# A change to a kernel

A Trainium2 kernel in Tile. Each change is traced through the code before it is run; then its result is given, and at the end why.

## The inputs

From the reference program:

~~~python
D_MODEL = 2048
BATCH = 1
SEQ = 256
DEPTH = 2
GLA_HEADS = 8
GLA_DK = 64
GLA_DV = 128
GLA_GATE_RANK = 16
GLA_GATE_NORM = 16.0
MOBA_HEADS = 8
MOBA_HEAD_DIM = 128
MOBA_BLOCK = 256
MOBA_TOPK = 3
MOBA_Q_CHUNK = 64
GDN_HEADS = 8
GDN_HEAD_DIM = 128
GDN_CONV = 4
S5_CHANNELS = 1024
S5_GROUP_CH = 16
S5_GROUPS = S5_CHANNELS // S5_GROUP_CH
S5_STATE = 64
LIN_CHUNK = 64
D_FF = 5632
FFN_CONV = 3
DEEPNORM_ALPHA = (2 * DEPTH) ** 0.25
DEEPNORM_BETA = (8 * DEPTH) ** -0.25
N_EVEN = (DEPTH + 1) // 2
N_ODD = DEPTH // 2
EVEN_SIZES = (GLA_HEADS * GLA_DK, GLA_HEADS * GLA_DK, GLA_HEADS * GLA_DV, GLA_GATE_RANK, GLA_HEADS * GLA_DV,
              MOBA_HEADS * MOBA_HEAD_DIM, MOBA_HEADS * MOBA_HEAD_DIM, MOBA_HEADS * MOBA_HEAD_DIM)
ODD_SIZES = (3 * GDN_HEADS * GDN_HEAD_DIM, GDN_HEADS * GDN_HEAD_DIM, GDN_HEADS, GDN_HEADS, S5_CHANNELS)
EVEN_IN = sum(EVEN_SIZES)
ODD_IN = sum(ODD_SIZES)
EVEN_OUT = GLA_HEADS * GLA_DV + MOBA_HEADS * MOBA_HEAD_DIM
~~~

The reference program's inputs, by name, type and shape:

~~~text
x: float32 [1, 256, 2048]
even_w_in: float32 [1, 2048, 6160]
gla_w_gate2: float32 [1, 16, 512]
gla_b_gate: float32 [1, 512]
gla_norm_g: float32 [1, 128]
even_w_out: float32 [1, 2048, 2048]
odd_w_in: float32 [1, 2048, 5136]
gdn_conv_w: float32 [1, 4, 3072]
gdn_a_log: float32 [1, 8]
gdn_dt_bias: float32 [1, 8]
gdn_norm_g: float32 [1, 128]
s5_a_re: float32 [1, 64, 64]
s5_a_im: float32 [1, 64, 64]
s5_b_re: float32 [1, 64, 64, 16]
s5_b_im: float32 [1, 64, 64, 16]
s5_c_re: float32 [1, 64, 16, 64]
s5_c_im: float32 [1, 64, 16, 64]
s5_d: float32 [1, 64, 16]
s5_log_step: float32 [1, 64]
s5_glu_w: float32 [1, 1024, 1024]
s5_glu_b: float32 [1, 1024]
odd_w_out: float32 [1, 2048, 2048]
ln_mix_g: float32 [2, 2048]
ln_mix_b: float32 [2, 2048]
ffn_w_up: float32 [2, 2048, 11264]
ffn_conv_w: float32 [2, 3, 11264]
ffn_w_down: float32 [2, 5632, 2048]
ln_ffn_g: float32 [2, 2048]
ln_ffn_b: float32 [2, 2048]
~~~

## The kernel

This version passes the check below. Parts that the changes do not touch are left out, as marked.

~~~python
import math
from contextlib import ExitStack, contextmanager
import concourse.bass as bass
import concourse.tile as tile
from concourse import mybir
F32 = mybir.dt.float32
F32R = mybir.dt.float32r
AF = mybir.ActivationFunctionType
ALU = mybir.AluOpType
AX = mybir.AxisListType
PSUM = bass.MemoryType.PSUM
DRAM = bass.MemoryType.DRAM
P = 128
T = 256
D = 2048
KT = D // P
DFF = 5632
NFF = DFF // 512
ALPHA = 4.0 ** 0.25
GQ, GK, GV, GR, MQ, MK, MV = 0, 512, 1024, 2064, 3088, 4112, 5136
ZC, BC, UC = 3072, 4096, 4112
BIG = 1.0e30
NW = 14
NG = 2
STEPS = 36
ALL = slice(None)
def consts():
# ... lines 28 to 30 left out
    parts = [
        ("ident", (j == c)),
        ("ones", np.ones((P, P))),
        ("col", np.tile(np.array([[1e-6, 1.0, -0.5, 0.0]]), (P, 1))),
        ("m16", (j % 16 == np.arange(16)[None, :])),
    ]
    even = [
        ("gmask", ((j <= c) & (j // 64 == c // 64))),
        ("scanm", np.tile((np.arange(64) != 0)[None, :], (P, 1))),
# ... lines 40 to 56 left out
    def __init__(self, tc, eng):
        self.tc, self.eng = tc, eng
    def __getattr__(self, name):
        f = getattr(self.eng, name)
        return lambda *a, **k: self.tc.keep_in_program_order(f(*a, **k))
class Build:
    def __init__(self, ctx, tc, I, O, cols):
        self.tc, self.nc, self.I, self.O = tc, tc.nc, I, O
        self.cols = cols
        nc = self.nc
        self.pe = nc.tensor
        ctx.enter_context(nc.allow_non_contiguous_dma(reason="strided weight blocks"))
        pool = lambda n, b, **k: ctx.enter_context(tc.tile_pool(name=n, bufs=b, **k))
# ... lines 70 to 74 left out
        self.W = self.cp.tile([P, NW, 2, 512], F32, name="W")
# ... lines 76 to 78 left out
        self.Xd = self.drp.tile([T, D], F32, name="Xd")
        self.XHt = [self.cp.tile([P, 2, 8, P], F32R, name=f"XH{k}") for k in range(2)]
        self.XLt = [self.cp.tile([P, 2, 8, P], F32R, name=f"XL{k}") for k in range(2)]
        ncst = sum(w for _, w in cols[0].values())
        cst = self.cp.tile([P, ncst], F32, name="cst")
# ... lines 84 to 87 left out
        self.eps6, self.one, self.mhalf = (col[:, k:k + 1] for k in range(3))
    def xh(self, t, k, n=None):
        return self.XHt[k // 8][:, t, k % 8, :] if n is None else self.XHt[k // 8][:, t, k % 8:k % 8 + n, :]
    def xl(self, t, k, n=None):
        return self.XLt[k // 8][:, t, k % 8, :] if n is None else self.XLt[k // 8][:, t, k % 8:k % 8 + n, :]
    def ps(self):
        return self.psp.tile([P, 512], F32, name="ps")
    def acc(self):
        return self.accp.tile([P, 512], F32, name="acc")
    def phase_consts(self, name, which):
        n = sum(w for _, w in self.cols[which].values())
        t = self.wk.tile([P, n], F32, name="cph")
        self.tc.keep_in_program_order(self.nc.sync.dma_start(t, self.I[name]))
        return {k: t[:, o:o + w] for k, (o, w) in self.cols[which].items()}
    def load_w(self, src, r0, c0, n, pre=None, lo_eng=None, ordered=False):
        nc = self.nc
        raw = self.rawp.tile([P, 4, 512], F32, name="raw")[:, :, :n]
# ... lines 105 to 110 left out
        for k0 in range(0, 4, NG):
            hi = self.hip.tile([P, NG, 512], F32R, name="hi")[:, :, :n]
            lo = self.lop.tile([P, NG, 512], F32R, name="lo")[:, :, :n]
# ... lines 114 to 122 left out
    def proj_a(self, src, c0, epi, n=512, nkt=KT, hooks=()):
        accs = [self.acc() for _ in range((n // P + 1) // 2)]
        for kg in range(nkt // 4):
            w = self.load_w(src, kg * 512, c0, n)
            if kg < len(hooks):
                for f in hooks[kg]:
                    f()
            self.group_a(accs, w, kg, n // P, nkt)
        epi(accs)
    def proj_first(self, src, c0, epi):
        accs = [[self.acc() for _ in range(2)] for _ in range(2)]
        for kg in range(KT // 4):
            if kg:
                self.load_x(4 * kg, 4)
            for ci in range(2):
                w = self.load_w(src, kg * 512, c0 + ci * 512, 512, pre=None if kg or ci else self.load_x, ordered=True)
                self.group_a(accs[ci], w, kg, 4, KT)
        for ci in range(2):
            epi(ci, accs[ci])
    def group_a(self, accs, w, kg, nct, nkt):
        for k in range(4):
            self.step_a(accs, w, kg * 4 + k, nct, nkt)
    def step_a(self, accs, w, kt, nct, nkt):
        xh, xl = self.xh(ALL, kt), self.xl(ALL, kt)
        for ct in range(nct):
            a = accs[ct // 2][:, (ct % 2) * T:(ct % 2) * T + T]
            wh, wl = (x[:, ct * P:ct * P + P] for x in w(kt % 4))
            self.pe.matmul(a, wh, xh, start=kt == 0 and ct % 2 == 0, stop=False, skip_group_check=True)
            self.pe.matmul(a, wh, xl, start=False, stop=False, skip_group_check=True)
            self.pe.matmul(a, wl, xh, start=False, stop=kt == nkt - 1, skip_group_check=True)
    def dense_a(self, src, c0, epi, nkt=KT):
        accs = [self.acc() for _ in range(2)]
        for kt in range(nkt):
            if kt % 4 == 0:
                w = self.load_w(src, kt * P, c0, 512)
            self.step_a(accs, w, kt, 4, nkt)
            if kt == nkt - 1:
                epi(accs)
            yield
    def dense_b(self, src, ks, c0, epi):
        accs = [self.acc() for _ in range(2)]
        n = 4 * len(ks)
        for kt in range(n):
# ... lines 166 to 169 left out
            for t in range(2):
                xh, xl = self.xh(t, k), self.xl(t, k)
                self.pe.matmul(accs[t], xh, wh, start=kt == 0, stop=False)
                self.pe.matmul(accs[t], xh, wl, start=False, stop=False)
                self.pe.matmul(accs[t], xl, wh, start=False, stop=kt == n - 1)
            if kt == n - 1:
                for t in range(2):
                    epi(t, accs[t])
            yield
    def proj_bt(self, src, c0, epi, buf, n=512, skip=0, side=None, tok_outer=True):
# ... lines 180 to 182 left out
        def ev(t, a):
            if t == 0:
                accs.extend(self.ps() for _ in range(nct // 2))
            if side:
                side(t, a[:, :skip])
            nc.scalar.copy(buf[:, t, :n - skip], a[:, skip:])
            for ct in range(nct):
                nc.tensor.transpose(accs[ct // 2][:, (ct % 2) * T + t * P:(ct % 2) * T + t * P + P],
                                    buf[:, t, ct * P:ct * P + P], self.ident)
        engs = [nc.vector] + [None] * 3 if tok_outer else None
        self.proj_b(src, 0, KT, c0, n, self.xlhs(0), ev, tok_outer=tok_outer, engs=engs)
        epi(accs)
    def proj_b(self, src, r0, nkt, c0, n, lhs, epi, tok_outer=False, engs=None):
        nc = self.nc
        accs = [self.acc() for _ in range(2)]
        W = {}
        def mms(kt, tok, part):
            wh, wl = W[kt // 4](kt % 4)
            xh, xl = lhs(kt, tok)
            a = accs[tok][:, :n]
            if part != 1:
                nc.tensor.matmul(a, xh, wh, start=kt == 0, stop=False)
                nc.tensor.matmul(a, xh, wl, start=False, stop=False)
            if part != 0:
                nc.tensor.matmul(a, xl, wh, start=False, stop=kt == nkt - 1)
        if engs:
            order = [(k, t, h) for t in (0, 1) for h in (0, 1) for k in range(nkt)]
# ... lines 210 to 221 left out
    def xlhs(self, kt0):
        return lambda kt, t: (self.xh(t, kt0 + kt), self.xl(t, kt0 + kt))
    def proj_halves(self, jobs):
        nc = self.nc
        held = [{} for _ in jobs]
        for t in range(2):
            for (src, r0, nkt, c0, lhs, epi), W in zip(jobs, held):
                a = self.acc()
                for k in range(nkt):
# ... lines 231 to 233 left out
                    xh, xl = lhs(k, t)
                    nc.tensor.matmul(a, xh, wh, start=k == 0, stop=False)
                    nc.tensor.matmul(a, xh, wl, start=False, stop=False)
                    nc.tensor.matmul(a, xl, wh, start=False, stop=k == nkt - 1)
                epi(t, a)
    def out_epi(self, cc, first, last):
        nc = self.nc
        def epi(t, a):
            z = self.X[cc][:, t, :]
            if first:
                nc.vector.scalar_tensor_tensor(z, z, ALPHA, a, op0=ALU.mult, op1=ALU.add)
            else:
                nc.vector.tensor_tensor(z, z, a, op=ALU.add)
            if last:
                if cc == 0:
                    self.st[t] = self.sm.tile([P, 4, 6], F32, name="st")
                nc.vector.bn_stats(self.st[t][:, cc, :], z)
                if cc == 3:
                    last(t)
        return epi
    def out_add(self, src, r0, nkt, lhs, first, last, ccs=range(4)):
        held = [cc for cc in ccs if last and cc >= 2]
        for cc in ccs:
            if cc not in held:
                self.proj_b(src, r0, nkt, cc * 512, 512, lhs, self.out_epi(cc, first, last))
        if held:
            self.proj_halves([(src, r0, nkt, cc * 512, lhs, self.out_epi(cc, first, last)) for cc in held])
    def ln_params(self, gsrc, bsrc, l, slots):
        self.gb = []
        for cc in range(4):
            w = self.w4(slots[cc])
            sl = slice(cc * 512, cc * 512 + 512)
            self.nc.sync.dma_start(w[:, 0], gsrc[l, sl].partition_broadcast(P))
            self.nc.sync.dma_start(w[:, 1], bsrc[l, sl].partition_broadcast(P))
            self.gb.append((w[:, 0], w[:, 1]))
    def layer_norm(self, t, final=False, spill=False):
        nc = self.nc
        mv = self.sm.tile([P, 2], F32, name="mv")
        nc.vector.bn_aggr(mv, self.st[t])
        rs = self.sm.tile([P, 1], F32, name="rs")
        nc.vector.tensor_scalar(rs, mv[:, 1:2], 1e-5, None, op0=ALU.add)
        nc.gpsimd.tensor_tensor(rs, rs, self.mhalf, op=ALU.pow)
        for cc in range(4):
            nc.vector.scalar_tensor_tensor(self.X[cc][:, t, :], self.X[cc][:, t, :], mv[:, 0:1], self.gb[cc][0],
                                           op0=ALU.subtract, op1=ALU.mult)
        for cc in range(4):
            sl = slice(cc * 512, cc * 512 + 512)
            b = self.gb[cc][1]
            z = self.X[cc][:, t, :]
            nc.vector.scalar_tensor_tensor(z, z, rs, b, op0=ALU.mult, op1=ALU.add)
            if final:
                nc.sync.dma_start(self.O["out"][t * P:t * P + P, sl], z)
                continue
            if spill:
                nc.sync.dma_start(self.Xd[t * P:t * P + P, sl], z)
            ps = self.ps()
            for q in range(4):
                nc.tensor.transpose(ps[:, q * P:q * P + P], z[:, q * P:q * P + P], self.ident)
            h = self.xh(t, cc * 4, 4)
            p4 = ps.rearrange("p (k c) -> p k c", k=4)
            nc.scalar.activation(h, p4, AF.Copy)
            nc.vector.tensor_tensor(self.xl(t, cc * 4, 4), p4, h.bitcast(F32), op=ALU.subtract)
    def reload_x(self, src):
        self.X = [self.w4(k) for k in range(4)]
        for cc in range(4):
            self.nc.sync.dma_start(self.X[cc], src[:, cc * 512:cc * 512 + 512].rearrange("(t p) d -> p t d", p=P))
    def load_x(self, k, n):
        nc = self.nc
        raw = self.w4(k // 4).rearrange("p t (k c) -> p t k c", k=4)[:, :, k % 4:k % 4 + n]
        if k == 0:
            nc.scalar.dma_start(raw, self.I["xt"][:, :, k:k + n, :])
        else:
            self.tc.keep_in_program_order(nc.sync.dma_start(raw, self.I["xt"][:, :, k:k + n, :]))
        h = self.xh(ALL, k, n)
        nc.scalar.activation(h, raw, AF.Copy)
        nc.vector.tensor_tensor(self.xl(ALL, k, n), raw, h.bitcast(F32), op=ALU.subtract)
    def split_to(self, kt, raw):
        nc = self.nc
        h = self.xh(ALL, kt)
        r = raw.rearrange("p (t c) -> p t c", t=2)
        nc.scalar.activation(h, r, AF.Copy)
        nc.vector.tensor_tensor(self.xl(ALL, kt), r, h.bitcast(F32), op=ALU.subtract)
    def conv_ffn(self, l, final, bg=None):
        nc, I = self.nc, self.I
        cw = self.wk.tile([P, 88, 3], F32, name="fcw")
        nc.sync.dma_start(cw, I["fcw"][l])
        up, down = I["ffn_w_up"][l], I["ffn_w_down"][l]
        hs = {}
        def conv(accs, ct0, dst):
            for ct in range(4):
                a = accs[ct // 2][:, (ct % 2) * T:(ct % 2) * T + T]
                w = lambda k: cw[:, ct0 + ct, k:k + 1]
                o = dst[:, ct, :]
                nc.scalar.activation(o, a, AF.Identity, scale=w(2))
                nc.vector.scalar_tensor_tensor(o[:, 1:], a[:, :T - 1], w(1), o[:, 1:], op0=ALU.mult, op1=ALU.add)
                nc.vector.scalar_tensor_tensor(o[:, 2:], a[:, :T - 2], w(0), o[:, 2:], op0=ALU.mult, op1=ALU.add)
        def pair(p):
            gt = self.w4k(4 + p % 2)
            def eg(accs):
                conv(accs, p * 4, gt)
                nc.scalar.activation(gt, gt, AF.Silu)
            def ev(accs):
                vt = self.w4k(6 + p % 2)
                conv(accs, 44 + p * 4, vt)
                nc.vector.tensor_tensor(vt, vt, gt, op=ALU.mult)
                hh = self.wk.tile([P, 4, T], F32R, name="hh", bufs=2)
                hl = self.wk.tile([P, 4, T], F32R, name="hl", bufs=2)
                nc.scalar.activation(hh, vt, AF.Copy)
                nc.vector.tensor_tensor(hl, vt, hh.bitcast(F32), op=ALU.subtract)
                hs[p] = (hh, hl)
            if p == 0:
                self.proj_bt(up, 0, eg, self.w4(8))
            else:
                self.proj_a(up, p * 512, eg)
            self.proj_a(up, DFF + p * 512, ev)
        def down_part(ps, last=None):
            lhs = lambda kt, t: tuple(h[:, kt % 4, t * P:t * P + P] for h in hs[ps[kt // 4]])
            self.out_add(down, ps[0] * 512, 4 * len(ps), lhs, ps[0] == 0, last)
        for p in range(NFF):
            pair(p)
            if bg and p in bg:
                bg[p]()
            if 0 < p < NFF - 1:
                down_part([p - 1])
        self.ln_params(I["ln_ffn_g"], I["ln_ffn_b"], l, (9, 10, 11, 12))
        down_part([NFF - 2, NFF - 1], lambda t: self.layer_norm(t, final, not final))
    def rms_rows(self, po, dst, ng, o, sq, eps):
        nc = self.nc
        r = self.sm.tile([P, 4], F32, name="rms")
        for u in range(4):
            nc.scalar.activation(sq[:, u, :], po[:, u * P:u * P + P], AF.Square, accum_out=r[:, u:u + 1])
        nc.vector.scalar_tensor_tensor(r, r, 1.0 / P, eps, op0=ALU.mult, op1=ALU.add)
        nc.gpsimd.tensor_tensor(r, r, self.mhalf.to_broadcast([P, 4]), op=ALU.pow)
        nc.vector.tensor_tensor(o, po.rearrange("p (u c) -> p u c", u=4), r.unsqueeze(2).to_broadcast([P, 4, P]),
                                op=ALU.mult)
        yield
        yield
        pt = self.ps()
        for u in range(4):
            self.pe.transpose(pt[:, u * P:u * P + P], o[:, u, :], self.ident)
        nc.vector.scalar_tensor_tensor(dst, pt, ng, dst, op0=ALU.mult, op1=ALU.mult)
    def even_mixer(self):
        nc, I, wk, sm = self.nc, self.I, self.wk, self.sm
        w_in, w_out = I["even_w_in"], I["even_w_out"]
        sgr2 = [self.w4k(4), self.w4k(5)]
        sgr = lambda k, n=1: sgr2[k // 4][:, k % 4:k % 4 + n, :]
        gv = [self.w4(6 + t).rearrange("p a c -> p (a c)") for t in range(2)]
        glr = sm.tile([P, 2, 16], F32, name="glr")
        zz = wk.tile([P, 256], F32, name="zz")
        nc.vector.memset(zz, 0.0)
        warm = self.ps()
        for k in range(4):
            nc.tensor.matmul(warm[:, :T], zz[:, :P], zz, start=True, stop=True)
        def eg(ci, accs):
            for b in range(2):
                nc.scalar.activation(sgr(ci * 4 + b * 2, 2), accs[b].rearrange("p (k c) -> p k c", k=2), AF.Silu)
        self.proj_first(w_in, GR, eg)
        pin = self.tc.keep_in_program_order
        pin(nc.sync.dma_start(self.cst, I["cst"]))
        C = self.phase_consts("cev", 1)
        wg2 = wk.tile([16, 512], F32, name="wg2")
        pin(nc.sync.dma_start(wg2, I["wg2"]))
        gbt = sm.tile([P, 4], F32, name="gbt")
        pin(nc.sync.dma_start(gbt, I["glab"]))
        ng = sm.tile([P, 1], F32, name="ng")
        pin(nc.sync.dma_start(ng, I["glan"]))
        def evl(t, a):
            nc.scalar.copy(gv[t][:, 768:1024], a[:, :256])
            nc.vector.tensor_copy(glr[:, t, :], a[:, 256:272])
        self.proj_b(w_in, 0, KT, GV + 768, 272, self.xlhs(0), evl)
        glT = wk.tile([16, T], F32, name="glT")
        ps = self.ps()
        for t in range(2):
            nc.tensor.transpose(ps[:16, t * P:t * P + P], glr[:, t, :], self.ident)
        nc.vector.tensor_copy(glT, ps[:16, :T])
        pt = self.w4k(8)
        ab = self.w4k(9)
        for j in range(4):
            if j % 2 == 0:
                ps = self.ps()
            a = ps[:, (j % 2) * T:(j % 2) * T + T]
            nc.tensor.matmul(a, wg2[:, j * P:j * P + P], glT, start=True, stop=True)
            nc.scalar.activation(ab[:, j, :], a, AF.Abs, bias=gbt[:, j:j + 1])
            nc.vector.tensor_scalar(pt[:, j, :], a, gbt[:, j:j + 1], -1.0, op0=ALU.add, op1=ALU.mult)
        nc.scalar.activation(ab, ab, AF.Exp, scale=-1.0)
        nc.scalar.activation(ab, ab, AF.Ln, bias=self.one)
        nc.vector.scalar_tensor_tensor(pt, pt, 0.0, ab, op0=ALU.max, op1=ALU.add)
        msk = self.w4(10).rearrange("p a (b c) -> p (a b) c", c=64)
        nc.gpsimd.tensor_copy(msk, C["scanm"][:, None, :].to_broadcast([P, 16, 64]))
        cum = self.w4(11).rearrange("p a (b c) -> p (a b) c", c=64)
        nc.vector.tensor_tensor_scan(cum.rearrange("p a b -> p (a b)"), msk.rearrange("p a b -> p (a b)"),
                                     pt.rearrange("p j c -> p (j c)"), 0.0, op0=ALU.mult, op1=ALU.add)
        ec = self.w4(8).rearrange("p a (b c) -> p (a b) c", c=64)
        en = self.w4(10).rearrange("p a (b c) -> p (a b) c", c=64)
        ed = self.w4(9).rearrange("p a (b c) -> p (a b) c", c=64)
        nc.scalar.activation(ec, cum, AF.Exp, scale=-1.0 / 16)
        nc.scalar.activation(en, cum, AF.Exp, scale=1.0 / 16)
        nc.vector.tensor_tensor(ed, cum, cum[:, :, 63:64].to_broadcast([P, 16, 64]), op=ALU.subtract)
        nc.scalar.activation(ed, ed, AF.Exp, scale=1.0 / 16)
        dec = sm.tile([P, 16, 1], F32, name="dec")
        nc.vector.tensor_copy(dec, ec[:, :, 63:64])
        ec, en, ed = (x.rearrange("p (j n) c -> p j (n c)", n=4) for x in (ec, en, ed))
        def ev0(t, a):
            nc.scalar.copy(gv[t][:, 0:512], a)
        self.proj_b(w_in, 0, KT, GV, 512, self.xlhs(0), ev0)
        def ev1(t, a):
            nc.scalar.copy(gv[t][:, 512:768], a)
        self.proj_b(w_in, 0, KT, GV + 512, 256, self.xlhs(0), ev1)
        def eq(accs):
            for b in range(2):
                s = ec[:, 2 * b:2 * b + 2, :].rearrange("p j c -> p (j c)")
                nc.vector.scalar_tensor_tensor(s, accs[b], 0.125, s, op0=ALU.mult, op1=ALU.mult)
        self.proj_a(w_in, GQ, eq)
        qe = ec
        def ek(accs):
            for b in range(2):
                for e in (ed, en):
                    s = e[:, 2 * b:2 * b + 2, :].rearrange("p j c -> p (j c)")
                    nc.vector.tensor_tensor(s, accs[b], s, op=ALU.mult)
        self.proj_a(w_in, GK, ek)
        ke, kd = en, ed
        kdT = self.w4(12)
        for t in range(2):
            ps = self.ps()
            for j in range(4):
                nc.tensor.transpose(ps[:, j * P:j * P + P], kd[:, j, t * P:t * P + P], self.ident)
            nc.scalar.copy(kdT[:, t, :], ps)
        gm = C["gmask"][:, None, :].to_broadcast([P, 4, P])
        at = {}
        for t in range(2):
            at2 = self.w4(13 + t).rearrange("p a (j c) -> p a j c", j=4)
            for o in (0, 64):
                ps = self.ps()
                for j in range(4):
                    nc.tensor.matmul(ps[:, j * P:j * P + P], ke[o:o + 64, j, t * P:t * P + P],
                                     qe[o:o + 64, j, t * P:t * P + P], start=True, stop=True)
                a = at2[:, o // 64]
                nc.vector.tensor_tensor(a, ps.rearrange("p (k c) -> p k c", k=4), gm, op=ALU.mult)
                at[t, o] = a
        for j in range(4):
            S = self.w4(15 + j % 2).rearrange("p a (n h c) -> p (a n) h c", n=2, h=2)
            nc.gpsimd.memset(S, 0.0)
            pse, pso = self.ps(), self.ps()
            for n, kv in ((0, pse[:, :T]), (1, pso[:, :T]), (2, pse[:, T:])):
                r = 64 * (n % 2)
                nc.tensor.matmul(kv, kdT[r:r + 64, n // 2, j * P:j * P + P],
                                 gv[n // 2][r:r + 64, j * 256:j * 256 + 256], start=True, stop=True)
                for hh, o in ((0, 0), (1, 64)):
                    src = kv[o:o + 64, 2 * o:2 * o + P]
                    dst = S[o:o + 64, n, hh, :]
                    if n == 0:
                        nc.vector.tensor_copy(dst, src)
                    else:
                        nc.vector.scalar_tensor_tensor(dst, S[o:o + 64, n - 1, hh, :], dec[o:o + 64, j * 4 + n, :], src,
                                                       op0=ALU.mult, op1=ALU.add)
            po = self.ps()
            for u in range(4):
                hh, t = u // 2, u % 2
                nc.tensor.matmul(po[:, u * P:u * P + P], at[t, 64 * hh][:, j, :],
                                 gv[t][:, (2 * j + hh) * P:(2 * j + hh) * P + P],
                                 start=u == 0, stop=False, skip_group_check=True)
            po4 = po.rearrange("p (h t c) -> p h t c", h=2, t=2)
            for n in range(1, 4):
                r = 64 * (n % 2)
                nc.tensor.matmul(po4[r:r + 64, :, n // 2, :], qe[:, j, n * 64:n * 64 + 64], S[:, n - 1],
                                 start=False, stop=n == 3, skip_group_check=True)
            w = self.w4(j % 2).rearrange("p a (u c) -> p a u c", u=4)
            for _ in self.rms_rows(po, sgr(2 * j, 2).rearrange("p k c -> p (k c)"), ng, w[:, 0], w[:, 1],
                          self.eps6.to_broadcast([P, 4])):
                pass
        scale = 128.0 ** -0.5
        mo = self.w4k(13)
        for hf in range(2):
            mq = self.w4k((2, 9)[hf])
            mk = self.w4k((3, 10)[hf])
            mv = self.w4((11, 12)[hf])
            for base, dst in ((MQ, mq), (MK, mk)):
                def em(accs, dst=dst):
                    for b in range(2):
                        nc.scalar.copy(dst[:, 2 * b:2 * b + 2, :], accs[b].rearrange("p (k c) -> p k c", k=2))
                self.proj_a(w_in, base + hf * 512, em)
            def emv(t, a, mv=mv):
                nc.scalar.copy(mv[:, t, :], a)
            self.proj_b(w_in, 0, KT, MV + hf * 512, 512, self.xlhs(0), emv)
            for q in range(4):
                h = hf * 4 + q
                slope = 2.0 ** -(h + 1)
                ps = self.ps()
                nc.tensor.matmul(ps[:, :P], mq[:, q, :P], mk[:, q, :P], start=True, stop=True)
                nc.tensor.matmul(ps[:, P:3 * P], mq[:, q, P:], mk[:, q, :], start=True, stop=True)
                sp = self.w4(15 + q % 3)
                sc, pT = sp[:, 0, :384], sp[:, 1, :384]
                nc.vector.scalar_tensor_tensor(sc, C["dist"], -slope / scale, ps[:, :384], op0=ALU.mult, op1=ALU.add)
                mx = sm.tile([P, 2], F32, name="m_x")
                su = sm.tile([P, 2], F32, name="m_u")
                blk = (slice(0, P), slice(P, 384))
                for t in range(2):
                    nc.vector.tensor_reduce(mx[:, t:t + 1], sc[:, blk[t]], axis=AX.X, op=ALU.max)
                nc.vector.tensor_scalar(mx, mx, -scale, None, op0=ALU.mult)
                for t in range(2):
                    nc.scalar.activation(sc[:, blk[t]], sc[:, blk[t]], AF.Exp, bias=mx[:, t:t + 1], scale=scale,
                                         accum_out=su[:, t:t + 1])
                nc.vector.reciprocal(su, su)
                for t in range(2):
                    nc.vector.tensor_scalar(sc[:, blk[t]], sc[:, blk[t]], su[:, t:t + 1], None, op0=ALU.mult)
                ps = self.ps()
                for b in range(3):
                    nc.tensor.transpose(ps[:, b * P:b * P + P], sc[:, b * P:b * P + P], self.ident)
                nc.scalar.copy(pT, ps[:, :384])
                po = self.ps()
                nc.tensor.matmul(po[:, :T], mv[:, 0, q * P:q * P + P], pT[:, :T],
                                 start=True, stop=False, skip_group_check=True)
                nc.tensor.matmul(po[:, P:T], mv[:, 1, q * P:q * P + P], pT[:, T:384],
                                 start=False, stop=True, skip_group_check=True)
                if hf == 0:
                    nc.scalar.copy(mo[:, q, :], po[:, :T])
                else:
                    self.split_to(8 + h, po[:, :T])
        self.reload_x(I["x"])
        for q in range(8):
            self.split_to(q, sgr(q)[:, 0, :])
        for q in range(4):
            self.split_to(8 + q, mo[:, q, :])
        self.out_add(w_out, 0, 8, self.xlhs(0), True, None)
        self.ln_params(I["ln_mix_g"], I["ln_mix_b"], 0, (6, 7, 8, 11))
        self.out_add(w_out, 1024, 8, self.xlhs(8), False,
                     self.layer_norm)
    def s5_prep_small(self):
        nc, I, wk = self.nc, self.I, self.wk
        V, A = Pinned(self.tc, nc.vector), Pinned(self.tc, nc.scalar)
        n = lambda nm: wk.tile([P, 32], F32, name=nm)
        are, aim, st = n("s_are"), n("s_aim"), n("s_st")
        nc.sync.dma_start(are, I["s5are"])
        nc.sync.dma_start(aim, I["s5aim"])
        for k in range(2):
            nc.sync.dma_start(st[64 * k:64 * k + 64, :], I["s5ls"][k, :].partition_broadcast(64))
        A.activation(st, st, AF.Exp)
        mag, ang, t0, t1 = n("s_mag"), n("s_ang"), n("s_t0"), n("s_t1")
        V.tensor_tensor(mag, are, st, op=ALU.mult)
        A.activation(mag, mag, AF.Exp)
        V.tensor_tensor(ang, aim, st, op=ALU.mult)
        M = 12582912.0
        V.tensor_scalar(t0, ang, 1.0 / (2 * math.pi), None, op0=ALU.mult)
        V.tensor_scalar(t0, t0, M, None, op0=ALU.add)
        V.tensor_scalar(t0, t0, -M, None, op0=ALU.add)
        c1 = 6.28125
        c2 = 1.93500518798828125e-3
        c3 = 2 * math.pi - c1 - c2
        for c in (c1, c2, c3):
            V.scalar_tensor_tensor(ang, t0, -c, ang, op0=ALU.mult, op1=ALU.add)
        V.tensor_scalar(ang, ang, math.pi * 0.9999999, -math.pi * 0.9999999, op0=ALU.min, op1=ALU.max)
        sn = n("s_sn")
        A.activation(sn, ang, AF.Sin)
        A.activation(t0, ang, AF.Sin, scale=0.5)
        V.tensor_tensor(t0, t0, t0, op=ALU.mult)
        V.tensor_scalar(t0, t0, -2.0, 1.0, op0=ALU.mult, op1=ALU.add)
        ar = wk.tile([P, 9, 32], F32, name="s_ar")
        ai = wk.tile([P, 9, 32], F32, name="s_ai")
        V.memset(ar[:, 0, :], 1.0)
        V.memset(ai[:, 0, :], 0.0)
        V.tensor_tensor(ar[:, 1, :], mag, t0, op=ALU.mult)
        V.tensor_tensor(ai[:, 1, :], mag, sn, op=ALU.mult)
        zr, zi, den = n("s_zr"), n("s_zi"), n("s_den")
        V.tensor_tensor(den, are, are, op=ALU.mult)
        V.tensor_tensor(t0, aim, aim, op=ALU.mult)
        V.tensor_tensor(den, den, t0, op=ALU.add)
        V.reciprocal(den, den)
        V.tensor_scalar(t1, ar[:, 1, :], -1.0, None, op0=ALU.add)
        V.tensor_tensor(zr, t1, are, op=ALU.mult)
        V.tensor_tensor(t0, ai[:, 1, :], aim, op=ALU.mult)
        V.tensor_tensor(zr, zr, t0, op=ALU.add)
        V.tensor_tensor(zr, zr, den, op=ALU.mult)
        V.tensor_tensor(zi, ai[:, 1, :], are, op=ALU.mult)
        V.tensor_tensor(t0, t1, aim, op=ALU.mult)
        V.tensor_tensor(zi, zi, t0, op=ALU.subtract)
        V.tensor_tensor(zi, zi, den, op=ALU.mult)
        for k in range(2, 9):
            V.tensor_tensor(t0, ar[:, k - 1, :], ar[:, 1, :], op=ALU.mult)
            V.tensor_tensor(t1, ai[:, k - 1, :], ai[:, 1, :], op=ALU.mult)
            V.tensor_tensor(ar[:, k, :], t0, t1, op=ALU.subtract)
            V.tensor_tensor(t0, ar[:, k - 1, :], ai[:, 1, :], op=ALU.mult)
            V.tensor_tensor(t1, ai[:, k - 1, :], ar[:, 1, :], op=ALU.mult)
            V.tensor_tensor(ai[:, k, :], t0, t1, op=ALU.add)
        self.s5p = (ar, ai, zr, zi)
        a8 = self.cp.tile([P, 2, 2, 32], F32, name="a8")
        for k in range(2):
            V.tensor_copy(a8[:, 0, k, :], ar[:, 8, :])
        V.tensor_scalar(a8[:, 1, 0, :], ai[:, 8, :], -1.0, None, op0=ALU.mult)
        V.tensor_copy(a8[:, 1, 1, :], ai[:, 8, :])
        self.a8 = a8
        dr = lambda nm, s: self.drp.tile(s, F32, name=nm)
        self.VTd, self.CAd = dr("VTd", [8, P, 2, 4, P]), dr("CAd", [8, P, 2, 4, P])
        self.Gd, self.TPd = dr("Gd", [64, 16, 256]), dr("TPd", [8, P, 1024])
        self.Ud, self.Yd = dr("Ud", [1024, 256]), dr("Yd", [1024, 256])
        dT = wk.tile([P, 8], F32, name="s_d")
        nc.sync.dma_start(dT, I["s5d"])
        self.s5dT = dT
        Gz = self.w4(13).rearrange("p a (q c) -> p (a q) c", q=4)
        nc.gpsimd.memset(Gz, 0.0)
        nc.sync.dma_start(self.Gd[:, :, 0:128].rearrange("(b g) c t -> (g c) b t", b=8), Gz)
    def s5_prep_windows(self, b):
        nc = self.nc
        tp = self.w4(13).rearrange("p a (q c) -> p (a q) c", q=4)
        for s in range(8):
            nc.sync.dma_start(tp[16 * s:16 * s + 16],
                              self.Gd[8 * b:8 * b + 8, :, 128 - 16 * s:256 - 16 * s].rearrange("g c t -> c g t"))
        return lambda: nc.sync.dma_start(self.TPd[b], tp.rearrange("p g t -> p (g t)"))
    def s5_prep_block(self, b):
        nc, I, wk = self.nc, self.I, self.wk
        G = nc.gpsimd
        store = self.s5_prep_windows(b - 1) if b else None
        ar, ai, zr, zi = self.s5p
        q0 = 4 * b
        bb = []
        br = wk.tile([P, 4, 16], F32, name="s_br")
        bi = wk.tile([P, 4, 16], F32, name="s_bi")
        cr = wk.tile([P, 4, 16], F32, name="s_cr")
        ci = wk.tile([P, 4, 16], F32, name="s_ci")
        for t, nm in ((br, "s5br"), (bi, "s5bi"), (cr, "s5cr"), (ci, "s5ci")):
            nc.sync.dma_start(t, I[nm][:, q0:q0 + 4, :])
        bbr = wk.tile([P, 4, 16], F32, name="s_bbr")
        bbi = wk.tile([P, 4, 16], F32, name="s_bbi")
        tt = wk.tile([P, 4, 16], F32, name="s_tt")
        zrb = zr[:, q0:q0 + 4].unsqueeze(2).to_broadcast([P, 4, 16])
        zib = zi[:, q0:q0 + 4].unsqueeze(2).to_broadcast([P, 4, 16])
        G.tensor_tensor(bbr, br, zrb, op=ALU.mult)
        G.tensor_tensor(tt, bi, zib, op=ALU.mult)
        G.tensor_tensor(bbr, bbr, tt, op=ALU.subtract)
        G.tensor_tensor(bbi, bi, zrb, op=ALU.mult)
        G.tensor_tensor(tt, br, zib, op=ALU.mult)
        G.tensor_tensor(bbi, bbi, tt, op=ALU.add)
        bd = wk.tile([P, 2, 4, 32], F32, name="s_bd")
        G.memset(bd, 0.0)
        for ri, bx in enumerate((bbr, bbi)):
            for g in range(2):
                G.tensor_copy(bd[64 * g:64 * g + 64, ri, :, 16 * g:16 * g + 16], bx[64 * g:64 * g + 64])
        w1 = self.w4(9).rearrange("p a (q s c) -> p a q s c", q=4, s=8)
        w1r, w1i = w1[:, 0], w1[:, 1]
        car, cai = (self.w4(k).rearrange("p a c -> p (a c)")[:, :576].rearrange("p (q t c) -> p q t c", q=4, t=9)
                    for k in (10, 11))
        tm = wk.tile([P, 4, 16], F32, name="s_tm")
        for k in range(9):
            arb = ar[:, k, q0:q0 + 4].unsqueeze(2).to_broadcast([P, 4, 16])
            aib = ai[:, k, q0:q0 + 4].unsqueeze(2).to_broadcast([P, 4, 16])
            if k < 8:
                o = w1r[:, :, 7 - k, :]
                G.tensor_tensor(o, bbr, arb, op=ALU.mult)
                G.tensor_tensor(tm, bbi, aib, op=ALU.mult)
                G.tensor_tensor(o, o, tm, op=ALU.subtract)
                o = w1i[:, :, 7 - k, :]
                G.tensor_tensor(o, bbi, arb, op=ALU.mult)
                G.tensor_tensor(tm, bbr, aib, op=ALU.mult)
                G.tensor_tensor(o, o, tm, op=ALU.add)
            o = car[:, :, k, :]
            G.tensor_tensor(o, cr, arb, op=ALU.mult)
            G.tensor_tensor(tm, ci, aib, op=ALU.mult)
            G.tensor_tensor(o, o, tm, op=ALU.subtract)
            o = cai[:, :, k, :]
            G.tensor_tensor(o, cr, aib, op=ALU.mult)
            G.tensor_tensor(tm, ci, arb, op=ALU.mult)
            G.tensor_tensor(o, o, tm, op=ALU.add)
        G.tensor_scalar(cai, cai, -1.0, None, op0=ALU.mult)
        VT = self.w4(12).rearrange("p a (q c) -> p a q c", q=4)
        for ri, w in ((0, w1r), (1, w1i)):
            ps = self.ps()
            for q in range(4):
                nc.tensor.transpose(ps[:, q * P:q * P + P], w[:, q].rearrange("p s c -> p (s c)"), self.ident)
            nc.scalar.copy(VT[:, ri], ps.rearrange("p (q c) -> p q c", q=4))
        nc.sync.dma_start(self.VTd[b], VT)
# ... lines 703 to 705 left out
        for ri, c in enumerate((car, cai)):
            for q in range(4):
                nc.tensor.matmul(ps[32 * q:32 * q + 32, :P], bd[:, ri, q, :], c[:, q, 0:8, :].rearrange("p t c -> p (t c)"),
                                 start=ri == 0, stop=ri == 1, skip_group_check=True)
        gs = wk.tile([P, P], F32, name="s_gs")
        nc.scalar.copy(gs, ps[:, :P])
# ... lines 712 to 715 left out
    def odd_mixer(self):
        nc, I, wk, sm = self.nc, self.I, self.wk, self.sm
        w_in, w_out = I["odd_w_in"], I["odd_w_out"]
        C = self.phase_consts("cod", 2)
        V = nc.vector
        cw = wk.tile([P, 24, 4], F32, name="gcw")
        nc.sync.dma_start(cw, I["gcw"])
        ng = sm.tile([P, 1], F32, name="ng")
        nc.sync.dma_start(ng, I["gdnn"])
        glub = wk.tile([P, 8], F32, name="glub")
        nc.sync.dma_start(glub, I["glub"])
        al = wk.tile([P, 8], F32, name="al")
        dtb = wk.tile([P, 8], F32, name="dtb")
        nc.sync.dma_start(al, I["alog"][0, :].partition_broadcast(P))
        nc.sync.dma_start(dtb, I["dtb"][0, :].partition_broadcast(P))
        bd = sm.tile([P, 2, 16], F32, name="bd")
        uh = [self.w4(k).rearrange("p a (k s n) -> p (a k) s n", s=8, n=32) for k in range(2)]
        uim = [self.w4(2 + k).rearrange("p a (g n) -> p (a g) n", n=32) for k in range(2)]
        def eu(k0):
            def f(accs):
                for b, a in enumerate(accs):
                    k = k0 + 2 * b
                    nc.scalar.copy(uh[k // 4][:, k % 4:k % 4 + 2], a.rearrange("p (k n s) -> p k s n", k=2, s=8))
                    nc.sync.dma_start(self.Ud[k * P:k * P + T].rearrange("(k p) f -> p k f", p=P),
                                      uh[k // 4][:, k % 4:k % 4 + 2].rearrange("p k s n -> p k (s n)"))
            return f
        self.proj_bt(w_in, UC + 256, eu(2), self.w4(4))
        self.proj_bt(w_in, BC, eu(0), self.w4(5), n=272, skip=16, side=lambda t, a: V.tensor_copy(bd[:, t, :], a),
                     tok_outer=False)
        self.proj_a(w_in, UC + 768, eu(6), n=256)
        for ci in range(2):
# ... lines 747 to 749 left out
        be = sm.tile([P, 2, 8], F32, name="be")
# ... lines 751 to 753 left out
        gg = sm.tile([P, 2, 8], F32, name="gg")
        ge = sm.tile([P, 2, 8], F32, name="ge")
# ... lines 756 to 762 left out
        gs = sm.tile([P, 2, 2, 8], F32, name="gs")
        self.cr = wk.tile([P, 2, P], F32R, name="cr")
        nc.gpsimd.tensor_copy(self.cr[:, 0], C["gt"])
        nc.gpsimd.tensor_copy(self.cr[:, 1], self.ones)
        def split2(hi, lo):
            V.tensor_copy(hi.bitcast(F32R), lo)
            V.tensor_tensor(lo, lo, hi, op=ALU.subtract)
        V.tensor_copy(gs[:, 1], gg)
        split2(gs[:, 0], gs[:, 1])
        ekd = sm.tile([P, 16], F32, name="ekd")
        nbe = sm.tile([P, 8], F32, name="nbe")
        def decays():
            ps = self.ps()
            self.pe.matmul(ps[:, 0:8], C["gt"], gg[:, 0, :], start=True, stop=True)
            self.pe.matmul(ps[:, 8:16], C["le"], gg[:, 1, :], start=True, stop=True)
            nc.scalar.activation(ekd, ps[:, :16], AF.Exp)
            V.scalar_tensor_tensor(nbe, ekd[:, 8:16], -1.0, be[:, 1, :], op0=ALU.mult, op1=ALU.mult)
# ... lines 780 to 785 left out
        def norms(hf, kind):
            dst = heads[hf][kind]
            sq = self.rawp.tile([P, 4, 512], F32, name="raw")[:, :2].rearrange("p a (k c) -> p (a k) c", k=2)
            nc.scalar.activation(sq, dst, AF.Square)
            pm = self.ps()
            for h in range(4):
                for t in range(2):
                    u = 2 * h + t
                    self.pe.matmul(pm[:, u:u + 1], sq[:, h, t * P:t * P + P], self.ones[:, :1], start=u == 0,
                                     stop=True, skip_group_check=True)
            if kind == 0:
                cq = facs[hf]["cq"] = sm.tile([P, 8], F32, name="cq")
                V.tensor_scalar(cq, pm[:, :8], 1e-6, 128e-6, op0=ALU.add, op1=ALU.mult)
            else:
                rk = sm.tile([P, 4, 2], F32, name="rk")
                r2 = sm.tile([P, 4, 2], F32, name="r2")
                V.tensor_scalar(rk.rearrange("p h t -> p (h t)"), pm[:, :8], 1e-6, None, op0=ALU.add)
                nc.gpsimd.tensor_tensor(rk, rk, self.mhalf.unsqueeze(2).to_broadcast([P, 4, 2]), op=ALU.pow)
                V.tensor_tensor(r2, rk, rk, op=ALU.mult)
                bh = be[:, :, 4 * hf:4 * hf + 4].rearrange("p t h -> p h t")
                br = facs[hf]["br"] = sm.tile([P, 4, 2], F32, name="br")
                b2 = facs[hf]["b2"] = sm.tile([P, 2, 4, 2], F32, name="b2")
                n2 = facs[hf]["n2"] = sm.tile([P, 4], F32, name="n2")
# ... lines 809 to 812 left out
        def head(hf, kind):
            ct0, dst = kind * 8 + hf * 4, heads[hf][kind]
            def eq(accs):
                for ct in range(4):
                    a = accs[ct // 2][:, (ct % 2) * T:(ct % 2) * T + T]
                    w = lambda k: cw[:, ct0 + ct, k:k + 1]
                    o = dst[:, ct, :]
                    nc.scalar.activation(o, a, AF.Identity, scale=w(3))
                    for s in range(1, 4):
                        V.scalar_tensor_tensor(o[:, s:], a[:, :T - s], w(3 - s), o[:, s:], op0=ALU.mult, op1=ALU.add)
                nc.scalar.activation(dst, dst, AF.Silu)
            return self.dense_a(w_in, ct0 * P, eq)
        def gate(hf):
            def ez(accs):
                for b in range(2):
                    nc.scalar.activation(zt(hf * 4 + b * 2, 2), accs[b].rearrange("p (k c) -> p k c", k=2), AF.Silu)
            return self.dense_a(w_in, ZC + hf * 512, ez)
        def glu():
            self.s5_y()
            self.reload_x(self.Xd)
            yield from self.s5_glu(glub)
        def out():
            for q in range(4):
                self.split_to(q, zt(q)[:, 0, :])
            for cc in range(3):
                yield from self.dense_b(w_out, (8, 12, 0), cc * 512, self.out_epi(cc, True, None))
        pairs = {}
        def gdn(hf, hp):
            def f():
                if (hf, hp) not in pairs:
                    pairs[hf, hp] = self.gdn_pair(C, heads[hf], hf, hp, facs[hf],
                                                  gs, ekd, zt, ng)
                next(pairs[hf, hp], None)
            return f
        ev = {}
        at = lambda i, f, *a: ev.setdefault(i, []).append((f, a))
# ... lines 849 to 864 left out
        for u in range(16):
# ... lines 866 to 871 left out
            if u % 4 == 3:
                at(k + 3, oback, u // 4)
        self.pe = Pinned(self.tc, nc.tensor)
        i = 0
        for g in [head(0, k) for k in range(3)] + [gate(0)] + [head(1, k) for k in range(3)] + [gate(1), glu(), out()]:
# ... lines 877 to 880 left out
        for i in sorted(ev):
            for f, a in ev[i]:
                f(*a)
        self.pe = nc.tensor
        self.out_add(w_out, 1024, 8, self.xlhs(8), True, None, (3,))
        for q in range(4, 8):
            self.split_to(q, zt(q)[:, 0, :])
        self.ln_params(I["ln_mix_g"], I["ln_mix_b"], 1, (9, 10, 11, 12))
        self.out_add(w_out, 512, 4, self.xlhs(4), False, self.layer_norm, range(2))
        self.proj_halves([(w_out, 512, 4, 1024, self.xlhs(4), self.out_epi(2, False, self.layer_norm)),
                          (w_out, 0, 8, 1536, self.xlhs(0), self.out_epi(3, False, self.layer_norm))])
    def gdn_pair(self, C, heads, hf, hp, sc, gs, ekd, zt, ng):
        nc, wk = self.nc, self.wk
        V, G = nc.vector, nc.gpsimd
# ... lines 895 to 904 left out
        row = lambda ap: ap[:, None, None, :].to_broadcast([P, 2, 2, P])
        flat = lambda w: w.rearrange("p u c -> p (u c)")
        ws = []
        for k in range(2):
            ws.append(wk.tile([P, 4, P], F32R, name="d_a", bufs=3))
# ... lines 910 to 918 left out
        for k in range(2):
            ws.append(wk.tile([P, 4, P], F32R, name="d_a", bufs=3))
# ... lines 921 to 932 left out
        for u, (hh, t) in enumerate(units):
# ... lines 934 to 940 left out
        at = dT
# ... lines 942 to 974 left out
        for u, (hh, t) in enumerate(units):
            self.pe.transpose(pv[:, u * P:u * P + P], vv[:, 2 * hp + hh, t * P:t * P + P], self.ident)
        for u, (hh, t) in enumerate(units):
# ... lines 978 to 980 left out
        for hh in range(2):
            self.pe.transpose(pk[:, hh * P:hh * P + P], kn[:, 2 * hp + hh, 0:P], self.ident)
        for hh in range(2):
# ... lines 984 to 986 left out
        for hh in range(2):
# ... lines 988 to 992 left out
        for hh in range(2):
# ... lines 994 to 997 left out
        for hh in range(2):
            self.pe.matmul(p2[:, hh * P:hh * P + P], kn[:, 2 * hp + hh, P:T], S1[:, hh, :], start=True, stop=True)
        for hh in range(2):
# ... lines 1001 to 1004 left out
        for hh in range(2):
# ... lines 1006 to 1009 left out
        for u, (hh, t) in enumerate(units):
            w = po[:, u * P:u * P + P]
            self.pe.matmul(w, at[:, u, :], vn[:, u, :], start=u == 0, stop=t == 0, skip_group_check=True)
            if t:
                self.pe.matmul(w, qd[:, hh, :], S1[:, hh, :], start=False, stop=True, skip_group_check=True)
        yield from self.rms_rows(po, zt(h0, 2).rearrange("p k c -> p (k c)"), ng, U, X, cq[:, 4 * hp:4 * hp + 4])
    def lockstep(self, *gens):
        gens = list(gens)
        while gens:
            gens = [g for g in gens if next(g, self) is None]
    def w4(self, k):
        return self.W[:, k] if k < NW else self.W2[:, k - NW]
    def w4k(self, k):
        return self.w4(k).rearrange("p a (k c) -> p (a k) c", k=2)
    def s5_chunk_states(self, uim):
        nc = self.nc
        X = self.X5 = self.W[:, 12:14].rearrange("p k a c -> p (k a c)").rearrange("p (n r q) -> p n r q", r=2, q=32)
        sT = [self.w4(11)[:, k] for k in range(2)]
        vt = lambda b: self.w4(9 + b % 2).rearrange("p a (q c) -> p a q c", q=4)
        def load(b2):
            for b in (2 * b2, 2 * b2 + 1):
                nc.sync.dma_start(vt(b), self.VTd[b])
        def prod(b2):
            ps = self.ps()
            for bb in range(2):
                b = 2 * b2 + bb
                VT = vt(b)
                p5 = ps[:, bb * T:bb * T + T].rearrange("p (r g c) -> p r g c", r=2, g=2)
                for gk in range(2):
                    for j in range(4):
                        self.pe.matmul(p5[32 * j:32 * j + 32, :, gk], uim[b // 4][:, (8 * b + 2 * j + gk) % 32, :],
                                         VT[:, :, j, 64 * gk:64 * gk + 64], start=True, stop=True, skip_group_check=True)
            nc.scalar.copy(sT[b2 % 2], ps)
            if b2 < 3:
                load(b2 + 1)
        def back(b2):
            pt = self.ps()
            for k in range(4):
                self.pe.transpose(pt[:, k * P:k * P + P], sT[b2 % 2][:, k * P:k * P + P], self.ident)
            for bb in range(2):
                q0 = 8 * b2 + 4 * bb
                nc.vector.tensor_copy(X[:, :, :, q0:q0 + 4].rearrange("p n r j -> p r j n"),
                                      pt[:, bb * T:bb * T + T].rearrange("p (r j n) -> p r j n", r=2, j=4))
        load(0)
        return ([lambda b=b: prod(b) for b in range(4)], [lambda b=b: back(b) for b in range(4)])
    def s5_scan(self):
        V = self.nc.vector
        X = self.X5
# ... lines 1058 to 1067 left out
    def s5_outputs(self, uim):
# ... lines 1069 to 1075 left out
        def clear():
            nc.gpsimd.memset(xb, 0.0)
        def carried(b):
            for gk in range(2):
                o = 64 * gk
                nc.gpsimd.tensor_copy(XBs[b % 2][o:o + 64, :, :, gk, 1:32],
                                      self.X5[o:o + 64, 0:31, :, 4 * b:4 * b + 4].rearrange("p n r q -> p r q n"))
        def load(u):
            b, h = u // 2, u % 2
            nc.sync.dma_start(CAs[h], self.CAd[b][:, :, 2 * h:2 * h + 2, :])
            nc.sync.dma_start(TPs[h], self.TPd[b].rearrange("p (g t) -> p g t", g=8)[:, 4 * h:4 * h + 4])
        def prod(u):
# ... lines 1088 to 1092 left out
            for j in range(4):
                self.pe.matmul(w[j], uim[b // 4][:, (8 * b + 4 * h + j) % 32, :], TPs[h][:, j, :],
                               start=True, stop=False, skip_group_check=True)
            for ri in range(2):
                for j in range(4):
                    self.pe.matmul(w[j], XBs[b % 2][:, ri, 2 * h + j // 2, j % 2, :], CAs[h][:, ri, j // 2, :],
                                   start=False, stop=ri == 1, skip_group_check=True)
            if u % 4 == 3:
                nc.scalar.copy(sO, pss[0])
        def back(bp):
            pt = self.ps()
            for i in range(4):
                self.pe.transpose(pt[:, i * P:i * P + P], sO[:, i * P:i * P + P], self.ident)
            nc.scalar.activation(yg, pt.rearrange("p (q g n) -> p q g n", g=2, n=32), AF.Gelu_apprx_tanh)
            for t in range(8):
                nc.sync.dma_start(self.Yd[256 * bp:256 * bp + 256, 32 * t:32 * t + 32].rearrange("(g c) n -> c g n", c=16),
                                  yg[16 * t:16 * t + 16].rearrange("p q g n -> p (q g) n"))
        return clear, carried, load, prod, back
    def s5_y(self):
        nc = self.nc
        for b in range(2):
            yr = self.rawp.tile([P, 4, 512], F32, name="raw").rearrange("p a b -> p (a b)")[:, :1024].rearrange("p (k c) -> p k c", k=4)
            nc.sync.dma_start(yr, self.Yd[512 * b:512 * b + 512].rearrange("(k p) f -> p k f", p=P))
            for h in range(2):
                s = yr[:, :, h * P:h * P + P]
                hi = self.xh(h, 4 * b, 4)
                nc.scalar.activation(hi, s, AF.Copy)
                nc.vector.tensor_tensor(self.xl(h, 4 * b, 4), s, hi.bitcast(F32), op=ALU.subtract)
    def s5_glu(self, glub):
        nc, wk = self.nc, self.wk
        V = nc.vector
# ... lines 1124 to 1140 left out
    def dump(self, name):
        nc = self.nc
        for which in ("XH", "XL"):
            n = f"{name}_{which}"
            if n in self.O:
                for k in range(2):
                    nc.sync.dma_start(self.O[n].rearrange("p (t k c) -> p t k c", t=2, k=16)[:, :, 8 * k:8 * k + 8],
                                      getattr(self, which + "t")[k].bitcast(F32))
        if f"{name}_X" in self.O:
            for cc in range(4):
                nc.sync.dma_start(self.O[f"{name}_X"].rearrange("p (t d) -> p t d", t=2)[:, :, cc * 512:cc * 512 + 512], self.X[cc])
    def run(self, upto=4):
# ... lines 1153 to 1158 left out
        if upto >= 2:
# ... lines 1160 to 1163 left out
            with self.phase("wk1"):
                self.conv_ffn(0, False, bg)
            self.dump("f0")
        if upto >= 3:
# ... lines 1168 to 1174 left out
    def phase(self, name, mixer=False):
        with self.tc.tile_pool(name=name, bufs=1) as wk:
            self.wk = wk
            if mixer:
                self.W2 = wk.tile([P, 7, 2, 512], F32, name="W2")
            yield
_INS = ["x", "even_w_in", "gla_w_gate2", "gla_b_gate", "gla_norm_g", "even_w_out", "odd_w_in", "gdn_conv_w", "gdn_a_log",
# ... lines 1182 to 1211 left out
def kernel(**inputs):
# ... lines 1213 to 1219 left out
    for name, (_, arr) in zip(("cst", "cev", "cod"), cst):
        arrays[name] = arr
    nc = _bacc.Bacc("TRN2", target_bir_lowering=False, num_devices=1, dynamic_dma_scratch_size=4096)
    I = {n: nc.dram_tensor(f"in_{n}_dram", a.shape, _mybir.dt.from_np(a.dtype), kind="ExternalInput").ap()
         for n, a in arrays.items()}
    O = {"out": nc.dram_tensor("out_0_dram", (T, D), F32, kind="ExternalOutput").ap()}
    with _tile.TileContext(nc, schedule_with_timeline_sim=True) as tc, ExitStack() as ctx:
        Build(ctx, tc, I, O, [c for c, _ in cst]).run()
# ... lines 1228 to 1230 left out
~~~

## The check

Each version is built for the chip and then run in the instruction-level simulator with its race detector on. The run must end, and the outputs must be finite and agree with the reference within bounds. A version can fail by a data race, a semaphore race, a deadlock, NaN or inf, wrong values, a read of memory that it has not written, or a refusal by the build. The simulator fills memory that was never written with NaN and refuses most reads of bytes that still belong to an earlier tile. Tile gives a tile its slot at its first write; tiles of one tag take their slots in the order in which the code first writes them, while other ready work may be reordered; a deadlock over slots is found when the kernel is built.

## Change 1, to the kernel above

~~~diff
--- before.py
+++ after.py
@@ -472,12 +472,13 @@
                 at[t, o] = a
         for j in range(4):
             S = self.w4(15 + j % 2).rearrange("p a (n h c) -> p (a n) h c", n=2, h=2)
-            nc.gpsimd.memset(S, 0.0)
             pse, pso = self.ps(), self.ps()
             for n, kv in ((0, pse[:, :T]), (1, pso[:, :T]), (2, pse[:, T:])):
                 r = 64 * (n % 2)
-                nc.tensor.matmul(kv, kdT[r:r + 64, n // 2, j * P:j * P + P],
-                                 gv[n // 2][r:r + 64, j * 256:j * 256 + 256], start=True, stop=True)
+                for hh, o in ((0, 0), (1, 64)):
+                    nc.tensor.matmul(kv[o:o + 64, 2 * o:2 * o + P], kdT[r:r + 64, n // 2, j * P + o:j * P + o + 64],
+                                     gv[n // 2][r:r + 64, j * 256 + 2 * o:j * 256 + 2 * o + P], start=True, stop=True,
+                                     skip_group_check=True)
                 for hh, o in ((0, 0), (1, 64)):
                     src = kv[o:o + 64, 2 * o:2 * o + P]
                     dst = S[o:o + 64, n, hh, :]
@@ -495,8 +496,9 @@
             po4 = po.rearrange("p (h t c) -> p h t c", h=2, t=2)
             for n in range(1, 4):
                 r = 64 * (n % 2)
-                nc.tensor.matmul(po4[r:r + 64, :, n // 2, :], qe[:, j, n * 64:n * 64 + 64], S[:, n - 1],
-                                 start=False, stop=n == 3, skip_group_check=True)
+                for hh, o in ((0, 0), (1, 64)):
+                    nc.tensor.matmul(po4[r:r + 64, hh, n // 2, :], qe[o:o + 64, j, n * 64:n * 64 + 64],
+                                     S[o:o + 64, n - 1, hh, :], start=False, stop=n == 3, skip_group_check=True)
             w = self.w4(j % 2).rearrange("p a (u c) -> p a u c", u=4)
             for _ in self.rms_rows(po, sgr(2 * j, 2).rearrange("p k c -> p (k c)"), ng, w[:, 0], w[:, 1],
                           self.eps6.to_broadcast([P, 4])):
~~~

### Trace

1. The diff, hunk by hunk.
- Hunk 1a removes `nc.gpsimd.memset(S, 0.0)` on `S` = `w4(15 + j % 2)`, that is `W2[:, 1]` or `W2[:, 2]`, viewed as [P, 4, 2, 128].
- Hunk 1b splits the `kv` matmul into two, with outputs `kv[0:64, 0:128]` and `kv[64:128, 128:256]` in `pse`/`pso` (tag "ps"), both `start=True`.
- Hunk 2 splits the state matmul into `po` into two per `n`, with operands on partitions 0:64 (hh=0) and 64:128 (hh=1).

2. Is any unwritten byte of `S` read without the memset? The writes are `dst = S[o:o + 64, n, hh, :]` for n = 0, 1, 2 and (hh, o) = (0, 0), (1, 64). The recurrence reads `S[o:o + 64, n - 1, hh, :]`, written one trip earlier. The new matmul reads `S[o:o + 64, n - 1, hh, :]` with n-1 = 0, 1, 2, exactly the written blocks. The off-diagonal blocks and n = 3 are never read. The only waits that go with the memset are its own and those on it. For j = 2 and 3, the vector write to `S` is still tracked against the matmul reads of trip j-2. Nothing stale is read.

3. Values of the split `kv`. The old product was [128, 256], and only `src = kv[o:o + 64, 2 * o:2 * o + P]` was read. For o = 0, lhsT columns are j·128+0..63 and rhs columns j·256+0..127. For o = 64, lhsT columns are j·128+64..127 and rhs columns j·256+128..255. These are the two diagonal blocks. For j = 3, o = 64, `kdT` ends at column 512 and `gv` at 1024, both in bounds. K = 64, M = 64, N = 128, and both operands start at r.

4. Written-bits in `pse`/`pso`. The Trainium skill (PSUM — Partial Sum Buffer) says a first matmul clears bits, not data, over the bank in the quadrants it writes. Each `kv` matmul is its own group and overwrites. At n = 2, `pse[:, T:]` clears bits over the n = 0 data, which stays readable. No sum is lost.

5. Row tiles in `pse`/`pso`. n = 0 has r = 0 into `pse`, n = 1 has r = 64 into `pso`, and n = 2 has r = 0 into `pse`. Both hh matmuls of one n share r and differ only in output partitions, so they are column tiles on disjoint quadrants. Each bank sees a single row tile, so this split is safe.

6. Values of hunk 2. The old form contracted over 128 partitions against a block-diagonal `S`. The new form contracts over the 64 partitions of the head, dropping only zero terms. The four earlier K = 128 matmuls write `po[:, u * P:u * P + P]` on all partitions with `start=u == 0`. Every bit in columns 0:512 is therefore set, and the `start=False` matmuls accumulate. The arithmetic matches.

7. Row tiles in `po`, one [P, 512] fp32 tile, which is one 2 KiB bank. The Trainium skill (TensorE: Matmul & The Clock Gate) takes the row of the tile position from the operands' start partition, here o, and the column from the output's start partition, here r.
- n = 1, r = 64: hh=0 is tile (0, 64) writing partitions 64:128, columns 0:128. hh=1 is tile (64, 64) writing partitions 64:128, columns 256:384.
- n = 2, r = 0: tiles (0, 0) and (64, 0), partitions 0:64, columns 128:256 and 384:512.
- n = 3, r = 64: tiles (0, 64) and (64, 64), partitions 64:128, columns 128:256 and 384:512.

In each n, two adjacent matmuls come from different row tiles and write the same bank and the same two quadrants.

8. Does anything separate the pair? They are neighbours on the TensorE queue. Their bytes are disjoint, so no data dependency links them, and Tile gives two TensorE instructions queue order only. Matmuls start and finish in order, but distinct row tiles run overlapped, a few nanoseconds apart. The hh=1 matmul waits for the vector write of `S[64:128, n - 1, 1, :]`. That wait does not wait for the hh=0 matmul to finish, and it may already be met because the four `at` matmuls stand ahead. The Trainium skill (PSUM — Partial Sum Buffer) states that different row tiles cannot access one bank at once and that software must synchronise them. It reports an error at four or more fp32 columns, and N here is 128. The earlier score loop `for o in (0, 64): ps = self.ps()` gives each row tile its own bank, while hunk 2 does not. The conflict stands, first at j = 0, n = 1.

9. Remaining checks. No tiles or tags are added, so space and slot order are unchanged. All operand starts are 0 or 64. The definition of the pool `psp` is left out.

10. Weighing. Reads of `S`, the values and the written-bits all close. The fault left is the unordered pair of row-tile writes into the bank of `po`, repeated twelve times. The forecast is a PSUM bank conflict reported as a data race. A refusal at build for the same pair is the less likely form.

Verdict before the run: it fails with a data race (chance of passing: 17 in 100).

### Result

The version failed with a data race.

~~~text
PsumBankConflict: PSUM bank conflict (core 0): PE WRITE(ps_1582) and the earlier PE WRITE(ps_1582) both use PSUM bank 4, partitions 64-95, and nothing orders them: the earlier instruction is PE instruction #1109 and engine PE is only synchronized with PE instructions through #1099. PSUM collision: two Tensor Engine matmuls from different row tiles (stationary operands at SBUF partitions 0 and 64, tiling mode 64x64) write the same PSUM bank quadrant (partitions 64-127 and 64-127) without ordering. The PE array runs different row tiles of one tiling mode concurrently; on trn2 this is NRT error 1004 (PSUM_COLLISION) at 4 or more fp32 columns per matmul and silently wrong sums at 1-2 columns.
Prior Instruction I-1587 :  PE Matmult wait:S[DVE_49]>=96 out=[dt.float32@ps_1582_set+32768:[[512, 64], [1, 128]]] in=[dt.float32@W2_88_set+1024:[[7168, 64], [1, 128]], dt.float32@W_70_set+8256:[[14336, 64], [1, 64]]] start_tensor_calc=False stop_tensor_calc=False tile_size=(64, 64) tile_position=(0, 64) 
Current Instruction I-1588 :  PE Matmult out=[dt.float32@ps_1582_set+33024:[[512, 64], [1, 128]]] in=[dt.float32@W2_88_set+459904:[[7168, 64], [1, 128]], dt.float32@W_70_set+925760:[[14336, 64], [1, 64]]] start_tensor_calc=False stop_tensor_calc=False tile_size=(64, 64) tile_position=(64, 64) 
~~~

## Trying a fix

Steps 7 and 8 found this. I-1587 and I-1588 are the `n = 1`, `j = 0` pair: stationary partitions 0 and 64, both writing partitions 64-127 of `ps_1582`, bank 4. A repair must give each head's row tile its own PSUM tile.

~~~diff
--- before.py
+++ after.py
@@ -361,10 +361,13 @@
         nc = self.nc
         r = self.sm.tile([P, 4], F32, name="rms")
+        m = 4 // len(po)
         for u in range(4):
-            nc.scalar.activation(sq[:, u, :], po[:, u * P:u * P + P], AF.Square, accum_out=r[:, u:u + 1])
+            c = (u % m) * P
+            nc.scalar.activation(sq[:, u, :], po[u // m][:, c:c + P], AF.Square, accum_out=r[:, u:u + 1])
         nc.vector.scalar_tensor_tensor(r, r, 1.0 / P, eps, op0=ALU.mult, op1=ALU.add)
         nc.gpsimd.tensor_tensor(r, r, self.mhalf.to_broadcast([P, 4]), op=ALU.pow)
-        nc.vector.tensor_tensor(o, po.rearrange("p (u c) -> p u c", u=4), r.unsqueeze(2).to_broadcast([P, 4, P]),
-                                op=ALU.mult)
+        for i, p in enumerate(po):
+            nc.vector.tensor_tensor(o[:, i * m:i * m + m, :], p[:, :m * P].rearrange("p (u c) -> p u c", u=m),
+                                    r[:, i * m:i * m + m].unsqueeze(2).to_broadcast([P, m, P]), op=ALU.mult)
         yield
         yield
@@ -488,15 +491,15 @@
                         nc.vector.scalar_tensor_tensor(dst, S[o:o + 64, n - 1, hh, :], dec[o:o + 64, j * 4 + n, :], src,
                                                        op0=ALU.mult, op1=ALU.add)
-            po = self.ps()
+            po = [self.ps(), self.ps()]
             for u in range(4):
                 hh, t = u // 2, u % 2
-                nc.tensor.matmul(po[:, u * P:u * P + P], at[t, 64 * hh][:, j, :],
+                nc.tensor.matmul(po[hh][:, t * P:t * P + P], at[t, 64 * hh][:, j, :],
                                  gv[t][:, (2 * j + hh) * P:(2 * j + hh) * P + P],
-                                 start=u == 0, stop=False, skip_group_check=True)
-            po4 = po.rearrange("p (h t c) -> p h t c", h=2, t=2)
+                                 start=t == 0, stop=False, skip_group_check=True)
             for n in range(1, 4):
                 r = 64 * (n % 2)
                 for hh, o in ((0, 0), (1, 64)):
-                    nc.tensor.matmul(po4[r:r + 64, hh, n // 2, :], qe[o:o + 64, j, n * 64:n * 64 + 64],
+                    c = (n // 2) * P
+                    nc.tensor.matmul(po[hh][r:r + 64, c:c + P], qe[o:o + 64, j, n * 64:n * 64 + 64],
                                      S[o:o + 64, n - 1, hh, :], start=False, stop=n == 3, skip_group_check=True)
             w = self.w4(j % 2).rearrange("p a (u c) -> p a u c", u=4)
@@ -1015,5 +1018,5 @@
             if t:
                 self.pe.matmul(w, qd[:, hh, :], S1[:, hh, :], start=False, stop=True, skip_group_check=True)
-        yield from self.rms_rows(po, zt(h0, 2).rearrange("p k c -> p (k c)"), ng, U, X, cq[:, 4 * hp:4 * hp + 4])
+        yield from self.rms_rows([po], zt(h0, 2).rearrange("p k c -> p (k c)"), ng, U, X, cq[:, 4 * hp:4 * hp + 4])
     def lockstep(self, *gens):
         gens = list(gens)
~~~

Each `po` bank now gets state matmuls from one row tile only, and its `t == 0` matmul clears its own bits. `rms_rows` reads the two halves and still takes one tile from `gdn_pair`. One more "ps" tile per `j` needs a slot, but `pse` and `pso` are released by vector reads that never wait on `po`. The risk left is how full-array matmuls order against row tile 64 in one bank; passing is likely. Chance of passing: 85 in 100.

The patched version passed the check.

The pass confirms that one bank per row tile cures the fault; it was not run on a chip. Both hunks of the change stay, at the price of a second "ps" tile and a second scaling instruction per `j`. "A repair must give" is too strong: the first kernel's full-height matmul has no row-tile pair either. "never wait on `po`" holds within one trip: the write to `S` after a read waits for the `po` matmuls of trip j-2.

## Why change 1 failed

The rule is the one in the message and in step 8: matmuls of different row tiles of one tiling mode run concurrently and must not write one PSUM bank quadrant unordered, even at disjoint columns. Before the change each `n` had one full-height matmul over `qe[:, j, n * 64:n * 64 + 64]` and `S[:, n - 1]`, so no pair existed. A chip would be harmed too: at 128 fp32 columns the message gives error 1004.

The trace in hindsight. The verdict before the run was right, and steps 7 and 8 decided it. One sentence of step 8 does not match the message: it has the hh=1 matmul wait for the vector write of `S`, but the second instruction of the pair carries no wait of its own, and the only wait printed is on the first. The conclusion of step 8 stands. The doubt in step 10 about a refusal at build is settled: the kernel built and the simulator stopped it. The patched version keeps the removed memset, the split `kv` matmuls and the split state matmuls, so its pass agrees with steps 2 to 6, in the simulator only. The definition of `psp`, left out as step 9 notes, left room for the second tile.

To carry over. When a full-height matmul is split by operand partitions (starts 0 and 64), list each piece's tile position and its output bank and quadrants. Pieces from different row tiles of one tiling mode that write the same bank quadrant unordered collide even at disjoint columns, while pieces that differ only in output partitions do not.
